# A change to a kernel

A Trainium2 kernel in Tile. Each change is traced through the code before it is run; then its result is given, and at the end why.

## The inputs

From the reference program:

~~~python
D_MODEL = 2048
BATCH = 1
SEQ = 256
DEPTH = 1
CHUNK = 64
EPS = 1e-6
HALF_STEP = 0.5
D_FF = 5632
CONV_DIM = 1024
CONV_WIDTH = 31
RET_HEADS = 4
RET_QK_DIM = 256
RET_V_DIM = 512
RET_QK = RET_HEADS * RET_QK_DIM
RET_V = RET_HEADS * RET_V_DIM
ROPE_BASE = 10000.0
N_MOD_LAYER = 9
IN_COLS = 2 * CONV_DIM + 2 * RET_QK + 2 * RET_V + 2 * D_MODEL
kernel_name = "chunk_causal_conv_retention_hybrid"
_drawn_inputs = setup_inputs
def setup_inputs(seed: int = 0) -> dict:
    key = jax.random.key(seed)
    ks = iter(jax.random.split(key, 32))
    L, D = DEPTH, D_MODEL
    def w(shape, fan_in):
        return jax.random.normal(next(ks), shape, jnp.float32) * (fan_in ** -0.5)
    def gain(shape):
        return 1.0 + 0.05 * jax.random.normal(next(ks), shape, jnp.float32)
    def bias(shape):
        return 0.02 * jax.random.normal(next(ks), shape, jnp.float32)
    return {
        "x": jax.random.normal(next(ks), (BATCH, SEQ, D), jnp.float32),
        "c": jax.random.normal(next(ks), (BATCH, D), jnp.float32),
        "ada_w": w((L, D, N_MOD_LAYER * D), D),
        "ada_b": bias((L, N_MOD_LAYER * D)),
        "ffn1_norm": gain((L, D)),
        "ffn1_w1": w((L, D, D_FF), D),
        "ffn1_w3": w((L, D, D_FF), D),
        "ffn1_w2": w((L, D_FF, D), D_FF),
        "mix_norm": gain((L, D)),
        "w_in": w((L, D, IN_COLS), D),
        "conv_dw_w": w((L, CONV_WIDTH, CONV_DIM), CONV_WIDTH),
        "conv_dw_b": bias((L, CONV_DIM)),
        "conv_ln_g": gain((L, CONV_DIM)),
        "conv_ln_b": bias((L, CONV_DIM)),
        "conv_pw_w": w((L, CONV_DIM, D), CONV_DIM),
        "ret_gn_g": gain((L, RET_V)),
        "ret_gn_b": bias((L, RET_V)),
        "ret_w_o": w((L, RET_V, D), RET_V),
        "w_out": w((L, D, D), D),
        "ffn2_norm": gain((L, D)),
        "ffn2_w1": w((L, D, D_FF), D),
        "ffn2_w3": w((L, D, D_FF), D),
        "ffn2_w2": w((L, D_FF, D), D_FF),
        "final_norm": gain((D,)),
        "ada_f_w": w((D, 2 * D), D),
        "ada_f_b": bias((2 * D,)),
    }
def setup_inputs(seed=0):
    import zlib
    import numpy as np
    out = dict(_drawn_inputs(seed))
    spreads = {}
    factors = {'ffn1_norm': 2.854,
     'conv_dw_b': 8.0,
     'conv_ln_g': 5.811,
     'conv_ln_b': 34.281,
     'ret_gn_g': 4.753,
     'ret_gn_b': 30.437,
     'ffn2_norm': 3.407}
    for name, (base, spread) in spreads.items():
        noise = np.random.default_rng([zlib.crc32(name.encode()), seed]).standard_normal(out[name].shape)
        drawn = base * np.exp(spread * noise) if base else spread * noise
        out[name] = jnp.asarray(drawn.astype(out[name].dtype))
    for name, factor in factors.items():
        out[name] = (out[name] * factor).astype(out[name].dtype)
    return out
~~~

## The kernel

This version passes the check below. Parts that the changes do not touch are left out, as marked.

~~~python
from contextlib import ExitStack
import numpy as np
import concourse.bass as bass
import concourse.tile as tile
from concourse import mybir
from concourse._compat import with_exitstack
F32 = mybir.dt.float32
F32R = mybir.dt.float32r
BF16 = mybir.dt.bfloat16
AF = mybir.ActivationFunctionType
ALU = mybir.AluOpType
P = 128
T = 256
D = 2048
ND = D // P
CONV = 1024
NC = CONV // P
TAPS = 31
PAD = TAPS - 1
H = 4
QK = 256
VD = 512
CHUNK = 64
EPS = 1e-6
S0 = 6
SETS = 4
KCUTS = [[0, 1, 6, 11, 16], [0, 2, 6, 11, 16], [0, 3, 6, 11, 16], [0, 3, 6, 11, 16]]
PACE = 0.9, 0.5
RUN_UP = 6, 5, 8, 20
GROUPS = [28, 16]
WARM = 4, 12
RAW, HI, LO = 4, 5, 5
ADA_FFN1, ADA_GATES, ADA_OUT, ADA_FFN2 = 0.7, 0.35, 0.65, 0.35
TAPS_HEADS, TAPS_GATES = 3.8, 3.2
V_N1, V_NM, V_N2, V_NF = 0, 16, 32, 48
V_AB = 64
V_FB = V_AB + 9 * ND
V_DW = V_FB + 2 * ND
V_DB = V_DW + NC * TAPS
V_LG = V_DB + NC
V_LB = V_LG + NC
V_GG = V_LB + NC
V_GB = V_GG + ND
V_ALL = V_GB + ND
@with_exitstack
def hybrid_layer(ctx, tc, xT, c, vecs, rope, decay, adaT, w13, w13s, w13t, mixs, w2g, w_ab, w_qk, w_v, w_g,
                 w_gc, w_gr, w_pw, w_o, w_out, out):
    nc = tc.nc
    V = nc.vector
    A = nc.scalar
    PE = nc.tensor
    keep = ctx.enter_context(tc.tile_pool(name="keep", bufs=1))
    wp = ctx.enter_context(tc.tile_pool(name="wp", bufs=1))
    dram = ctx.enter_context(tc.tile_pool(name="dram", bufs=1, space=bass.MemoryType.DRAM))
    psum = ctx.enter_context(tc.tile_pool(name="psum", bufs=4, space=bass.MemoryType.PSUM))
    def sb(pool, shape, name, dt=F32, tag=None, bufs=None):
        return pool.tile(shape, dt, name=name, tag=tag or name, bufs=bufs)
    def bank(name="ps"):
        return psum.tile([P, 512], F32, name=name, tag="mm", bufs=8)
    crow = sb(keep, [1, D], "crow", tag="h")
    nc.sync.dma_start(crow, c)
    vec = sb(keep, [P, V_ALL], "vec")
    x = sb(keep, [P, ND, T], "x1", tag="x")
    x_away = dram.tile([P, ND, T], F32, name="x_away")
    pin = tc.keep_in_program_order
    def raw_load(src, n):
        r = wp.tile([P, 2048], F32, name="raw", tag="raw", bufs=RAW)
        nc.sync.dma_start(r[:, :n], src)
        return r
    def ada_load(j, t):
        return raw_load(adaT[(j * ND + t) * P:(j * ND + t + 1) * P, :], D)
    first = [ada_load(1, 0)]
    pin(nc.sync.dma_start(vec, vecs))
    for t in range(0, ND, 4):
        pin(nc.sync.dma_start(x[:, t:t + 4], xT[:, t:t + 4]))
    first.append(ada_load(0, 0))
    ones = sb(keep, [P, P], "ones")
    V.memset(ones, 1.0)
    spare = sb(keep, [P, T], "spare", BF16)
    V.memset(spare, 1.0)
    def run_up(n):
        ps = bank("run_up")
        for i in range(n):
            pin(PE.matmul(ps[:, 0:T], spare[:, 0:P], spare, start=True, stop=True, skip_group_check=True))
    cb = sb(keep, [P, D], "cb")
    def cb_part(u):
        ps = bank("cb_ps")
        pin(PE.matmul(ps, ones[0:1, :], crow[:, u * 512:(u + 1) * 512], start=True, stop=True))
        pin(A.activation(cb[:, u * 512:(u + 1) * 512], ps, AF.Silu))
    mod = sb(keep, [P, 11, ND], "mod")
    half_g = sb(keep, [P, 2, ND], "half_g")
    scale = sb(keep, [P, 4, ND], "scale")
    def apart(pool, name, n):
        if name not in set_apart:
            set_apart.add(name)
            nc.gpsimd.memset(pool.tile([P, n // 4], F32, name=name, tag=name, bufs=1), 0.0)
    set_apart = set()
    def ada_reduce(j, t, r):
        b = V_AB + j * ND + t
        tc.keep_in_program_order(V.tensor_tensor_reduce(r, r, cb, 1.0, vec[:, b:b + 1], op0=ALU.mult, op1=ALU.add,
                                                        accum_out=mod[:, j, t:t + 1]))
        if j in (2, 8):
            V.tensor_scalar(half_g[:, j // 8, t:t + 1], mod[:, j, t:t + 1], 0.5, None, op0=ALU.mult)
        elif j in SCALES:
            n, vn = SCALES[j]
            set_scale(n, j, vn, t, t + 1)
    def set_scale(n, j, vn, lo=0, hi=ND):
        V.scalar_tensor_tensor(out=scale[:, n, lo:hi], in0=mod[:, j, lo:hi], scalar=1.0,
                               in1=vec[:, vn + lo:vn + hi], op0=ALU.add, op1=ALU.mult)
    SCALES = {1: (0, V_N1), 4: (1, V_NM), 7: (2, V_N2), 10: (3, V_NF)}
    ada_todo = [(j, t) for j in (2, 4, 3, 5, 7, 6, 8, 10, 9) for t in range(ND)]
    credit = [0.0]
    ada_there = []
    def ada_ahead():
        if ada_todo:
            j, t = ada_todo.pop(0)
            ada_there.append((j, t, ada_load(j, t)))
    def ada_done():
        while ada_there:
            ada_reduce(*ada_there.pop(0))
    def ada_until(j, t=ND - 1):
        while (j, t) in ada_todo:
            ada_done()
            ada_ahead()
        if (j, t) in [e[:2] for e in ada_there]:
            ada_done()
# ... lines 127 to 129 left out
    later = []
    def after(n, fn):
        later.append([n, fn])
    def tick():
        ada_done()
        credit[0] += rate["ada"]
        if credit[0] >= 1.0:
            credit[0] -= 1.0
            ada_ahead()
        taps_credit[0] += rate["taps"]
        while taps_credit[0] >= 1.0:
            taps_credit[0] -= 1.0
            if taps:
                taps.pop(0)()
        due = []
        for e in later:
            e[0] -= 1
            if e[0] <= 0:
                due.append(e)
        for e in due:
            later.remove(e)
            e[1]()
    def flush_later():
        while later:
            later.sort(key=lambda e: e[0])
            later.pop(0)[1]()
    def prep(src, nk, w, ticks=True, pinned=False):
        n = nk * w
        r = raw_load(src, n)
        hk = (nk + 1) // 2
        got = []
        for k0 in range(0, nk, hk):
            k1 = min(nk, k0 + hk)
            c0, c1 = k0 * w, k1 * w
            apart(wp, "apart_w", 64)
            hi = wp.tile([P, 1024], F32R, name="hi", tag="hi", bufs=HI)
            i = A.copy(hi[:, :c1 - c0], r[:, c0:c1])
            if pinned:
                pin(i)
            lo = wp.tile([P, 1024], F32R, name="lo", tag="lo", bufs=LO)
            apart(wp, "apart_s", 192)
            V.tensor_tensor(lo[:, :c1 - c0], r[:, c0:c1], hi[:, :c1 - c0].bitcast(F32), op=ALU.subtract)
            for k in range(k0, k1):
                b = slice((k - k0) * w, (k - k0 + 1) * w)
                got.append((hi[:, b], lo[:, b], hi))
        if ticks:
            tick()
        return got
    def mm3(o, st, mv, start, stop, skip=False):
        PE.matmul(o, st[0], mv[0], start=start, stop=False, skip_group_check=skip)
        PE.matmul(o, st[0], mv[1], start=False, stop=False, skip_group_check=skip)
        PE.matmul(o, st[1], mv[0], start=False, stop=stop, skip_group_check=skip)
    def by_halves(o, st, mv, stop=False, skip=False):
        for c in (0, P):
            PE.matmul(o[:, c:c + P], st, mv[:, c:c + P], start=False, stop=stop, skip_group_check=skip)
    def gemm(o, w, mv, k0=0, k2=None, anew=False):
        n = len(w)
        if k2 is None:
            k2 = n
        while k0 < k2:
# ... lines 190 to 201 left out
            k0 = k1
    def pair(ws, mv, anew=False):
        ps = bank()
        for u in range(2):
            gemm(ps[:, u * T:(u + 1) * T], ws[u](), mv, anew=anew and u == 0)
        return ps
    def two(ps):
        return ps.rearrange("p (u t) -> p u t", u=2)
    eps = sb(keep, [P, 1], "eps")
    V.memset(eps, EPS)
    idle = sb(keep, [P, 1], "idle")
    ssq = sb(keep, [P, 2, T], "ssq")
    def table(f, seen):
        return A.activation(idle, seen, f, bias=eps[:, 0:1], scale=0.0)
    def warm(n, mv):
        ps = bank("warm")
        for i in range(n):
            PE.matmul(ps[:, 0:P], ones, mv[:, 0:P], start=True, stop=True, skip_group_check=True)
    def rstd_from(sums, n, name, pin=lambda i: i):
        y = sb(keep, [P, T], name + "_y", tag="rs_y")
        w = sb(keep, [P, T], name + "_w", tag="rs_w")
        r = sb(keep, [P, T], name + "_r", tag="rs_r")
        pin(A.activation(y, sums, AF.Abs_reciprocal_sqrt, bias=eps[:, 0:1], scale=1.0 / n))
        pin(V.tensor_scalar(w, sums, -0.5 / n, -0.5 * EPS, op0=ALU.mult, op1=ALU.add))
        pin(V.tensor_tensor(w, w, y, op=ALU.mult))
        pin(V.tensor_tensor(w, w, y, op=ALU.mult))
        pin(V.scalar_tensor_tensor(out=r, in0=w, scalar=1.5, in1=y, op0=ALU.add, op1=ALU.mult))
        return r
    def partition_sums(parts, name):
        ps = bank(name)[:, 0:T]
        for i, p in enumerate(parts):
            PE.matmul(ps, ones, p, start=i == 0, stop=i == len(parts) - 1)
        return ps
    def new_h():
        return sb(keep, [P, ND, 2, T], "h", F32R)
    def bc(r, n):
        return r.unsqueeze(1).to_broadcast([P, n, T])
    def squares(pool, t, tag="sq", bufs=1):
        if t == 0:
            A.activation(ssq, x[:, 0:2], AF.Square)
        else:
            sq = sb(pool, [P, 2, T], "sq", tag=tag, bufs=bufs)
            A.activation(sq, x[:, t:t + 2], AF.Square)
            V.tensor_tensor(ssq, ssq, sq, op=ALU.add)
    class Stream:
        def __init__(self, pool, gate, tags=("sq", "sq1")):
            self.pool, self.gate, self.tags = pool, gate, tags
        def into_x(self, t, ps):
            V.scalar_tensor_tensor(out=x[:, t], in0=ps, scalar=self.gate[:, t:t + 1], in1=x[:, t],
                                   op0=ALU.mult, op1=ALU.add)
        def add(self, t, ps, last=True, store=False):
            for u in range(2):
                self.into_x(t + u, ps[:, u * T:(u + 1) * T])
            if last:
                squares(self.pool, t, self.tags[0])
            if store:
                nc.scalar.dma_start(x_away[:, t:t + 2], x[:, t:t + 2])
        def finish(self, ws, mv, name, store=False, more=True):
            t = ND - 2
            sq = [sb(self.pool, [P, T], "sq1", tag=self.tags[1], bufs=2) for _ in range(2)]
            ps = bank()[:, 0:T]
            gemm(ps, ws[0](), mv)
            V.tensor_tensor(ssq[:, 0], ssq[:, 0], ssq[:, 1], op=ALU.add)
            self.into_x(t, ps)
            A.activation(sq[0], x[:, t], AF.Square)
            V.tensor_tensor(sq[0], sq[0], ssq[:, 0], op=ALU.add)
            ps, sums = bank()[:, 0:T], bank(name)[:, 0:T]
            w = ws[1]()
            gemm(ps, w, mv, 0, len(w) // 2)
            PE.matmul(sums, ones, sq[0], start=True, stop=False)
            gemm(ps, w, mv, len(w) // 2)
            self.into_x(t + 1, ps)
            V.tensor_tensor(sq[1], x[:, t + 1], x[:, t + 1], op=ALU.mult)
            if more:
                warm(WARM[0], ones)
            PE.matmul(sums, ones, sq[1], start=False, stop=True)
            if more:
                warm(WARM[1], sq[1])
            if store:
                nc.scalar.dma_start(x_away[:, t:t + 2], x[:, t:t + 2])
            return rstd_from(sums, D, name)
    def modulated(pool, dst, t, r, n, j, between=None, spare="s"):
        a = sb(pool, [P, T], "xr", tag="g", bufs=2)
        V.tensor_tensor(a, x[:, t], r, op=ALU.mult)
        if between:
            between()
        if t < 2:
            A.activation(dst[:, t, 0], a, AF.Identity, bias=mod[:, j, t:t + 1], scale=scale[:, n, t:t + 1])
            f = sb(pool, [P, T], "hf", tag=spare, bufs=4 if spare == "s" else 1)
            V.tensor_scalar(f, a, scale[:, n, t:t + 1], mod[:, j, t:t + 1], op0=ALU.mult, op1=ALU.add)
            V.tensor_tensor(dst[:, t, 1], f, dst[:, t, 0].bitcast(F32), op=ALU.subtract)
            return
        A.activation(a, a, AF.Identity, bias=mod[:, j, t:t + 1], scale=scale[:, n, t:t + 1])
        A.copy(dst[:, t, 0], a)
        V.tensor_tensor(dst[:, t, 1], a, dst[:, t, 0].bitcast(F32), op=ALU.subtract)
    def normed(pool, r, n, j, spare="s"):
        dst = new_h()
        for t in range(ND):
            modulated(pool, dst, t, r, n, j, spare=spare)
        return [dst[:, t] for t in range(ND)]
    def across_first(w, h, banks):
        for b0 in range(0, 2 * S0, S0):
            for half in range(3):
                for b in range(b0, b0 + S0):
                    pin(PE.matmul(banks[b // 2][:, b % 2 * T:(b % 2 + 1) * T], w[b][half // 2], h[:, half % 2],
                                  start=b % 2 == 0 and half == 0, stop=False, skip_group_check=True))
    def across(w, h, banks, start, stop, anew=False):
        for b in range(2 * S0):
            o = banks[b // 2][:, b % 2 * T:(b % 2 + 1) * T]
            if anew and b == 0:
                PE.matmul(o, w[b][0], h[:, 0], start=start, stop=False, skip_group_check=True)
                by_halves(o, w[b][0], h[:, 1], skip=True)
                by_halves(o, w[b][1], h[:, 0], stop, True)
                continue
            mm3(o, w[b], (h[:, 0], h[:, 1]), start and b % 2 == 0, stop, skip=True)
    def prep_first(src, between):
        n = S0 * P
        r = raw_load(src, 2 * n)
        his, los = [], []
        for u in range(2):
            apart(wp, "apart_w", 64)
            his.append(wp.tile([P, 1024], F32R, name="hi", tag="hi", bufs=HI))
            pin(A.copy(his[u][:, :n], r[:, u * n:(u + 1) * n]))
            los.append(wp.tile([P, 1024], F32R, name="lo", tag="lo", bufs=LO))
            apart(wp, "apart_s", 192)
        between()
        for u in range(2):
            pin(V.tensor_tensor(los[u][:, :n], r[:, u * n:(u + 1) * n], his[u][:, :n].bitcast(F32), op=ALU.subtract))
        return [(his[u][:, b * P:(b + 1) * P], los[u][:, b * P:(b + 1) * P], his[u]) for u in range(2) for b in range(S0)]
    def side_by_side(srcs, h, ks, banks, ticks=True):
        for i, k in enumerate(ks):
            w = prep(srcs[k], 2 * S0, P, ticks)
            across(w, h[k], banks, i == 0, i == len(ks) - 1, i == 1)
    def hidden(pool, s):
        a = sb(pool, [P, T], "a", tag="s", bufs=4)
        A.activation(a, s[:, 0], AF.Silu)
        V.tensor_tensor(a, a, s[:, 1], op=ALU.mult)
        hl = sb(pool, [P, 2, T], "s2", F32R, tag="s2", bufs=GROUPS[0] + 1)
        A.copy(hl[:, 0], a)
        V.tensor_tensor(hl[:, 1], a, hl[:, 0].bitcast(F32), op=ALU.subtract)
        return hl
    def ffn(pool, i, h, s, store, name):
        f0 = 0
        for g, n in enumerate(GROUPS):
            last = g == len(GROUPS) - 1
            begun = f0 + len(s)
            for f in range(begun, f0 + n):
                ps = pair([lambda u=u: prep(w13[i, u, f], ND, P) for u in range(2)], h, f == begun)
                s.append(hidden(pool, two(ps)))
            st = Stream(pool, half_g[:, i])
            cuts = [0, n] if n <= ND else [0, n // 2, n]
            for t in range(0, ND, 2):
                if last and t == ND - 4:
                    table(AF.Abs_reciprocal_sqrt, x[:, t - 1, 0:1])
                    ada_until(9 if i else 3)
                    ada_done()
                    rate["ada"] = 0.0
                ada_until(8 if i else 2, t + 1)
                if last:
                    ada_until(10 if i else 4, t + 1)
                ws = [lambda u=u: [e for a, b in zip(cuts, cuts[1:])
                                   for e in prep(w2g[i][g][t + u, :, a * P:b * P], b - a, P)]
                      for u in range(2)]
                if last and t == ND - 2:
                    return st.finish(ws, s, name, store, i == 0)
                st.add(t, pair(ws, s, t == 0), last, last and store)
            f0 += n
            s = []
    with tc.tile_pool(name="ffn1", bufs=1) as pool:
        hh = new_h()
        sq = [sb(pool, [P, 2, T], "sq", tag="s2", bufs=GROUPS[0] + 1) for _ in range(0, ND, 2)]
        ps = bank("r0")[:, 0:T]
        def square(i, e):
            a = x[:, 2 * i:2 * i + 2]
            pin(A.activation(sq[i], a, AF.Square) if e is A else e.tensor_tensor(sq[i], a, a, op=ALU.mult))
        def join(i, j):
            pin(V.tensor_tensor(sq[i], sq[i], sq[j], op=ALU.add))
        def total(i):
            for u in range(2):
                pin(PE.matmul(ps, ones, sq[i][:, u], start=i == 0 and u == 0, stop=i == 6 and u == 1,
                              skip_group_check=True))
        run_up(RUN_UP[0])
        cb_part(0)
        cb_part(1)
        square(0, A)
        square(1, V)
        join(0, 1)
        cb_part(2)
        square(2, A)
        square(3, V)
        join(2, 3)
        join(0, 2)
        cb_part(3)
        run_up(RUN_UP[1])
        total(0)
        run_up(RUN_UP[2])
        for i in range(4, 8):
            square(i, A)
        pin(table(AF.Abs_reciprocal_sqrt, sq[7][:, 0, 0:1]))
        ada_reduce(1, 0, first[0])
        join(4, 5)
        total(4)
        join(6, 7)
        total(6)
        run_up(RUN_UP[3])
        ada_reduce(0, 0, first[1])
        r = rstd_from(ps, D, "r0", pin)
        h = [hh[:, t] for t in range(ND)]
        def unlock(half):
            t = half // 2
            if t == 0:
                if half:
                    modulated(pool, hh, t, r, 0, 0)
            elif half % 2 == 0:
                ada_reduce(1, t, ada_load(1, t))
            else:
                ada_reduce(0, t, ada_load(0, t))
                modulated(pool, hh, t, r, 0, 0)
        parts = [None] * (SETS * S0)
        s = [None] * (SETS * S0)
        locked = list(range(2 * ND))
        due = 0.0
        units = []
        for g in range(len(KCUTS[0]) - 1):
            units += [(st, k) for st in (range(SETS) if g % 2 == 0 else reversed(range(SETS)))
                      for k in range(KCUTS[st][g], KCUTS[st][g + 1])]
        visits = 0
        ahead = []
        for i, (st, k) in enumerate(units):
            while i and locked and (locked[0] <= 2 * k + 1 or due >= 1.0):
                due = max(0.0, due - 1.0)
                unlock(locked.pop(0))
            due += PACE[0] if i < 11 else PACE[1]
            begins = i == 0 or units[i - 1][0] != st
            ends = i == len(units) - 1 or units[i + 1][0] != st
            if begins:
                banks = [bank() for _ in range(S0)]
            visits += begins
            if i:
                across(ahead.pop() if ahead else prep(w13s[st, k], 2 * S0, P, False), h[k], banks, begins, ends,
                       begins and visits % 2 == 0)
            else:
                w = prep_first(w13s[0, 0], lambda: [unlock(locked.pop(0)) for _ in range(2)])
                ahead.append(prep(w13s[units[1]], 2 * S0, P, False, True))
                across_first(w, h[0], banks)
            for b in range(S0 if ends else 0):
                f = st * S0 + b
                o = two(banks[b])
                if parts[f] is None:
                    parts[f] = sb(pool, [P, 2, T], "part", tag="s2", bufs=GROUPS[0] + 1)
                    A.copy(parts[f], o)
                else:
                    V.tensor_tensor(parts[f], o, parts[f], op=ALU.add)
                if k == ND - 1:
                    s[f] = hidden(pool, parts[f])
        r = ffn(pool, 0, h, s, True, "r1")
        h = normed(pool, r, 1, 3)
    with tc.tile_pool(name="mix", bufs=1) as pool:
        y = sb(pool, [P, NC, PAD + T + 2], "y")
        V.memset(y[:, :, 0:PAD], 0.0)
        acc = sb(pool, [P, NC, T], "acc")
        og = sb(keep, [P, ND, T], "og", tag="x")
        def t512(name):
            return sb(pool, [P, 2, T], name, tag="t512", bufs=3)
        def glu(t, ps):
            g = sb(pool, [P, T], "g", bufs=2)
            A.activation(g, ps[:, T:], AF.Sigmoid)
            V.tensor_tensor(y[:, t, PAD:PAD + T], ps[:, 0:T], g, op=ALU.mult)
            dw = V_DW + t * TAPS
            def tap(k):
                if k == 0:
                    V.tensor_scalar(acc[:, t], y[:, t, 0:T], vec[:, dw:dw + 1], vec[:, V_DB + t:V_DB + t + 1],
                                    op0=ALU.mult, op1=ALU.add)
                else:
                    tc.keep_in_program_order(V.scalar_tensor_tensor(
                        out=acc[:, t], in0=y[:, t, k:k + T], scalar=vec[:, dw + k:dw + k + 1],
                        in1=acc[:, t], op0=ALU.mult, op1=ALU.add))
            taps.extend([lambda k=k: tap(k) for k in range(TAPS)])
        def normal(dst, n, name, done):
            a = sb(pool, [P, 2, T], name + "_a", tag="cs_a", bufs=1)
            V.tensor_tensor(a, dst[:, 0:2], dst[:, 2:4], op=ALU.add)
            for t in range(4, n, 2):
                V.tensor_tensor(a, a, dst[:, t:t + 2], op=ALU.add)
            def centre():
                m = sb(pool, [P, T], name + "_mean", tag="mean", bufs=1)
                A.activation(m, partition_sums([a[:, 0], a[:, 1]], name + "_m"), AF.Copy, scale=1.0 / (n * P))
                for t in range(0, n, 4):
                    V.tensor_tensor(dst[:, t:t + 4], dst[:, t:t + 4], bc(m, 4), op=ALU.subtract)
                b = sb(pool, [P, 2, T], name + "_b", tag="cs_a", bufs=1)
                A.activation(b, dst[:, 0:2], AF.Square)
                for t in range(2, n, 2):
                    q = sb(pool, [P, 2, T], name + "_q", tag="cs_q", bufs=1)
                    A.activation(q, dst[:, t:t + 2], AF.Square)
                    V.tensor_tensor(b, b, q, op=ALU.add)
                after(2, lambda: finish(b))
            def finish(b):
                r = rstd_from(partition_sums([b[:, 0], b[:, 1]], name + "_v"), n * P, name)
                for t in range(0, n, 4):
                    V.tensor_tensor(dst[:, t:t + 4], dst[:, t:t + 4], bc(r, 4), op=ALU.mult)
                done()
            after(2, centre)
        def gate(src, t):
            return pair([lambda u=u: prep(src[t + u], ND, P) for u in range(2)], h, t == 8)
        z = []
        def conv_out():
            rate["ada"] = ADA_OUT
            zs = [sb(pool, [P, NC // 2, 2, T], f"z{i}", F32R, tag="y" if i == 0 else "z1") for i in range(2)]
            for t in range(NC):
                zt = zs[t // 4][:, t % 4]
                A.activation(acc[:, t], acc[:, t], AF.Identity, bias=vec[:, V_LB + t:V_LB + t + 1],
                             scale=vec[:, V_LG + t:V_LG + t + 1])
                g = sb(pool, [P, T], "g", bufs=2)
                A.activation(g, acc[:, t], AF.Sigmoid)
                V.tensor_tensor(acc[:, t], acc[:, t], g, op=ALU.mult)
                A.copy(zt[:, 0], acc[:, t])
                V.tensor_tensor(zt[:, 1], acc[:, t], zt[:, 0].bitcast(F32), op=ALU.subtract)
                z.append(zt)
        with tc.tile_pool(name="mix1", bufs=1) as p1:
            cs = sb(p1, [P, 2, T], "cs")
            nc.sync.dma_start(cs, rope)
            def halves(src, name):
                hi = sb(p1, [P, 2, T], name + "_hi", F32R)
                lo = sb(p1, [P, 2, T], name + "_lo", F32R)
                A.copy(hi, src)
                V.tensor_tensor(lo, src, hi.bitcast(F32), op=ALU.subtract)
                return hi, lo
            def rotary(ps, name):
                a, b, f = t512("rot_a"), t512("rot_b"), t512("rot_f")
                V.tensor_tensor(a, two(ps), bc(cs[:, 0], 2), op=ALU.mult)
                V.tensor_tensor(b, two(ps), bc(cs[:, 1], 2), op=ALU.mult)
                V.tensor_tensor(f[:, 0], a[:, 0], b[:, 1], op=ALU.subtract)
                V.tensor_tensor(f[:, 1], b[:, 0], a[:, 1], op=ALU.add)
                return halves(f, name)
            def q_and_k(hd):
                got = []
                for which in range(2):
                    ps = pair([lambda u=u: prep(w_qk[which, hd, u], ND, P) for u in range(2)], h)
                    got.append(rotary(ps, "qk"[which]))
                return got
            def value(hd):
                banks = bank(), bank()
                for q in range(4):
                    w = prep(w_v[hd, q], 4, VD)
                    for k in range(4):
                        kt = q * 4 + k
                        for tb, b in enumerate(banks):
                            ts = slice(tb * P, (tb + 1) * P)
                            mm3(b, (h[kt][:, 0, ts], h[kt][:, 1, ts]), w[k], kt == 0, kt == ND - 1)
                hi = sb(p1, [P, 2, VD], "v_hi", F32R)
                lo = sb(p1, [P, 2, VD], "v_lo", F32R)
                for tb, b in enumerate(banks):
                    A.copy(hi[:, tb], b)
                    V.tensor_tensor(lo[:, tb], b, hi[:, tb].bitcast(F32), op=ALU.subtract)
                return hi, lo
            def scores(hd, qk):
                (q_hi, q_lo), (k_hi, k_lo) = qk
                dm = sb(p1, [P, 2, T], "dm", bufs=2)
                nc.sync.dma_start(dm, decay[hd])
                ps = bank()
                for m in range(2):
                    ms = slice(m * P, (m + 1) * P)
                    for d in range(2):
                        mm3(ps[:, m * T:(m + 1) * T], (k_hi[:, d, ms], k_lo[:, d, ms]),
                            (q_hi[:, d], q_lo[:, d]), d == 0, d == 1)
                apart(p1, "apart_p", 192)
                sc = t512("sc")
                V.tensor_tensor(sc, two(ps), dm, op=ALU.mult)
                return halves(sc, "p")
            def outputs(hd, v, p):
                oh = og[:, hd * 4:(hd + 1) * 4]
                for e in range(0, 4, 2):
                    ps = bank()
                    for u in range(2):
                        es = slice((e + u) * P, (e + u + 1) * P)
                        for m in range(2):
                            mm3(ps[:, u * T:(u + 1) * T], (v[0][:, m, es], v[1][:, m, es]),
                                (p[0][:, m], p[1][:, m]), m == 0, m == 1)
                    A.copy(oh[:, e:e + 2], two(ps))
                def gain():
                    for e in range(4):
                        t = hd * 4 + e
                        A.activation(oh[:, e], oh[:, e], AF.Identity, bias=vec[:, V_GB + t:V_GB + t + 1],
                                     scale=vec[:, V_GG + t:V_GG + t + 1])
                normal(oh, 4, f"gn{hd}", gain)
            rate["ada"] = 0.0
            banks = [bank() for _ in range(S0)]
            side_by_side(mixs, h, range(ND), banks)
            rate["taps"] = TAPS_HEADS
            qk = [rotary(banks[0], "q")]
            apart(p1, "apart_k", 64)
            qk.append(rotary(banks[1], "k"))
            for t in range(S0 - 2):
                glu(t, banks[2 + t])
            v = value(0)
            for hd in range(H):
                p = scores(hd, qk)
                if hd == 0:
                    for t in range(S0 - 2, NC):
                        glu(t, pair([lambda u=u: prep(w_ab[u, t], ND, P) for u in range(2)], h))
                if hd < H - 1:
                    qk = q_and_k(hd + 1)
                else:
                    ps_g = gate(w_g, 0)
                outputs(hd, v, p)
                if hd < H - 1:
                    v = value(hd + 1)
        with tc.tile_pool(name="mix2", bufs=1) as p2:
            r2 = sb(p2, [P, ND, 2, T], "r2", F32R)
            rate["ada"] = ADA_GATES
            rate["taps"] = TAPS_GATES
            def halved(dst, t, src):
                A.copy(dst[:, t:t + 2, 0], src)
                V.tensor_tensor(dst[:, t:t + 2, 1], src, dst[:, t:t + 2, 0].bitcast(F32), op=ALU.subtract)
# ... lines 615 to 671 left out
    with tc.tile_pool(name="ffn2", bufs=1) as pool:
        rate["ada"] = ADA_FFN2
        banks = [bank() for _ in range(S0)]
# ... lines 675 to 687 left out
def _blocks(w):
    k, n = w.shape
    return np.ascontiguousarray(
        w.reshape(k // P, P, n // P, P).transpose(2, 1, 0, 3).reshape(n // P, P, k))
def _cols(v):
    return np.asarray(v).reshape(-1, P).T
def _rope():
    inv = 10000.0 ** (-np.arange(0, QK, 2, dtype=np.float32) / np.float32(QK))
    ang = np.arange(T, dtype=np.float32)[None, :] * inv.astype(np.float32)[:, None]
    return np.stack([np.cos(ang), np.sin(ang)], axis=1).astype(np.float32)
def _decay():
    i = np.arange(T)
    far = np.abs(i[:, None] - i[None, :]).astype(np.float64)
    seen = (i[:, None] // CHUNK) <= (i[None, :] // CHUNK)
    out = []
    for hd in range(H):
        g = np.log(1.0 - 2.0 ** (-5.0 - hd))
        m = np.where(seen, np.exp(far * g), 0.0) * QK ** -0.5
        out.append(m.reshape(2, P, T).transpose(1, 0, 2))
    return np.ascontiguousarray(np.stack(out).astype(np.float32))
def kernel(**inputs):
# ... lines 709 to 725 left out
    first = w13[0, :, :SETS * S0].reshape(2, SETS, S0, P, ND, P)
    arrays["w13s"] = con(first.transpose(1, 4, 3, 2, 0, 5).reshape(SETS, ND, P, 2 * S0 * P))
    first = w13[1, :, :S0].reshape(2, S0, P, ND, P)
# ... lines 729 to 742 left out
    first = np.concatenate([w_in[cut[1]:cut[1] + 2], w_in[cut[2]:cut[2] + 2],
                            w_in[:2 * NC].reshape(2, NC, P, D)[:, :n].transpose(1, 0, 2, 3).reshape(2 * n, P, D)])
# ... lines 745 to 753 left out
    ap = {n: nc.dram_tensor(f"in_{n}", v.shape, mybir.dt.from_np(v.dtype), kind="ExternalInput").ap()
          for n, v in arrays.items()}
    out = nc.dram_tensor("out_0", (P, ND, T), F32, kind="ExternalOutput").ap()
# ... lines 757 to 763 left out
~~~

## The check

Each version is built for the chip and then run in the instruction-level simulator with its race detector on. The run must end, and the outputs must be finite and agree with the reference within bounds. A version can fail by a data race, a semaphore race, a deadlock, NaN or inf, wrong values, a read of memory that it has not written, or a refusal by the build. The simulator fills memory that was never written with NaN and refuses most reads of bytes that still belong to an earlier tile. Tile gives a tile its slot at its first write; tiles of one tag take their slots in the order in which the code first writes them, while other ready work may be reordered; a deadlock over slots is found when the kernel is built. The race detector takes semaphore waits and drains, with what follows from them, as order. Queue order serves between TensorE's matmuls and transposes, except in the row-tile case below; on another engine it does not order a compute instruction's write after an earlier compute instruction's read, whatever the distance. It also counts as data races, when nothing orders them, two engines on one PSUM bank and 32-partition quadrant, reads included; two matmuls from different row tiles of one tiling mode into one bank and quadrant; and two Pool instructions in which different Q7 cores both read or both write the same 16 partitions, the cores being counted from each operand's start partition. A wait on an engine's compute instruction covers its earlier compute instructions. Most reads of SBUF or PSUM bytes last written under another tensor's name are refused, padding included.

## Change 1, to the kernel above

~~~diff
--- before.py
+++ after.py
@@ -24,13 +24,14 @@
 EPS = 1e-6
 S0 = 6
 SETS = 4
-KCUTS = [[0, 1, 6, 11, 16], [0, 2, 6, 11, 16], [0, 3, 6, 11, 16], [0, 3, 6, 11, 16]]
-PACE = 0.9, 0.5
-RUN_UP = 6, 5, 8, 20
+VISITS = [(0, 0, 1), (1, 0, 1), (2, 0, 2), (3, 0, 3), (0, 1, 4), (1, 1, 5), (2, 2, 6), (3, 3, 8), (0, 4, 9), (1, 5, 11),
+          (2, 6, 12), (3, 8, 16), (0, 9, 16), (1, 11, 16), (2, 12, 16)]
+PACE = 0.65
+RUN_UP = 15, 3, 24
 GROUPS = [28, 16]
 WARM = 4, 12
 RAW, HI, LO = 4, 5, 5
-ADA_FFN1, ADA_GATES, ADA_OUT, ADA_FFN2 = 0.7, 0.35, 0.65, 0.35
+ADA_FFN1, ADA_GATES, ADA_OUT, ADA_FFN2 = 0.55, 0.45, 0.65, 0.35
 TAPS_HEADS, TAPS_GATES = 3.8, 3.2
 V_N1, V_NM, V_N2, V_NF = 0, 16, 32, 48
 V_AB = 64
@@ -57,35 +58,41 @@
         return pool.tile(shape, dt, name=name, tag=tag or name, bufs=bufs)
     def bank(name="ps"):
         return psum.tile([P, 512], F32, name=name, tag="mm", bufs=8)
-    crow = sb(keep, [1, D], "crow", tag="h")
-    nc.sync.dma_start(crow, c)
+    pin = tc.keep_in_program_order
+    ones = sb(keep, [P, P], "ones")
+    spare = sb(keep, [P, T], "spare", BF16)
+    V.memset(spare, 1.0)
+    cpad = sb(keep, [P, D], "cpad", tag="h")
+    V.memset(cpad, 0.0)
+    pin(nc.sync.dma_start(cpad[0:1, :], c))
+    V.memset(ones, 1.0)
     vec = sb(keep, [P, V_ALL], "vec")
     x = sb(keep, [P, ND, T], "x1", tag="x")
     x_away = dram.tile([P, ND, T], F32, name="x_away")
-    pin = tc.keep_in_program_order
-    def raw_load(src, n):
+    def raw_load(src, n, pieces=1):
         r = wp.tile([P, 2048], F32, name="raw", tag="raw", bufs=RAW)
-        nc.sync.dma_start(r[:, :n], src)
+        for u in range(pieces):
+            k = slice(u * n // pieces, (u + 1) * n // pieces)
+            nc.sync.dma_start(r[:, k], src[:, k])
         return r
-    def ada_load(j, t):
-        return raw_load(adaT[(j * ND + t) * P:(j * ND + t + 1) * P, :], D)
+    def ada_load(j, t, pieces=1):
+        return raw_load(adaT[(j * ND + t) * P:(j * ND + t + 1) * P, :], D, pieces)
+    def x_load(t0, t1):
+        for t in range(t0, t1, 4):
+            pin(nc.sync.dma_start(x[:, t:t + 4], xT[:, t:t + 4]))
+    x_load(0, ND // 2)
+    pin(nc.sync.dma_start(vec[:, :V_DW], vecs[:, :V_DW]))
     first = [ada_load(1, 0)]
-    pin(nc.sync.dma_start(vec, vecs))
-    for t in range(0, ND, 4):
-        pin(nc.sync.dma_start(x[:, t:t + 4], xT[:, t:t + 4]))
-    first.append(ada_load(0, 0))
-    ones = sb(keep, [P, P], "ones")
-    V.memset(ones, 1.0)
-    spare = sb(keep, [P, T], "spare", BF16)
-    V.memset(spare, 1.0)
+    x_load(ND // 2, ND)
+    first.append(ada_load(0, 0, 2))
+    up = bank("run_up")
     def run_up(n):
-        ps = bank("run_up")
         for i in range(n):
-            pin(PE.matmul(ps[:, 0:T], spare[:, 0:P], spare, start=True, stop=True, skip_group_check=True))
+            pin(PE.matmul(up[:, 0:T], spare[:, 0:P], spare, start=True, stop=True, skip_group_check=True))
     cb = sb(keep, [P, D], "cb")
     def cb_part(u):
         ps = bank("cb_ps")
-        pin(PE.matmul(ps, ones[0:1, :], crow[:, u * 512:(u + 1) * 512], start=True, stop=True))
+        pin(PE.matmul(ps, ones, cpad[:, u * 512:(u + 1) * 512], start=True, stop=True))
         pin(A.activation(cb[:, u * 512:(u + 1) * 512], ps, AF.Silu))
     mod = sb(keep, [P, 11, ND], "mod")
     half_g = sb(keep, [P, 2, ND], "half_g")
@@ -95,10 +102,15 @@
             set_apart.add(name)
             nc.gpsimd.memset(pool.tile([P, n // 4], F32, name=name, tag=name, bufs=1), 0.0)
     set_apart = set()
+    half_sum = mod[:, 10, ND - 1:]
+    def ada_piece(j, t, r, piece=0, pieces=1):
+        b = V_AB + j * ND + t
+        k = slice(piece * D // pieces, (piece + 1) * D // pieces)
+        pin(V.tensor_tensor_reduce(r[:, k], r[:, k], cb[:, k], 1.0, half_sum if piece else vec[:, b:b + 1],
+                                   op0=ALU.mult, op1=ALU.add,
+                                   accum_out=half_sum if piece < pieces - 1 else mod[:, j, t:t + 1]))
     def ada_reduce(j, t, r):
-        b = V_AB + j * ND + t
-        tc.keep_in_program_order(V.tensor_tensor_reduce(r, r, cb, 1.0, vec[:, b:b + 1], op0=ALU.mult, op1=ALU.add,
-                                                        accum_out=mod[:, j, t:t + 1]))
+        ada_piece(j, t, r)
         if j in (2, 8):
             V.tensor_scalar(half_g[:, j // 8, t:t + 1], mod[:, j, t:t + 1], 0.5, None, op0=ALU.mult)
         elif j in SCALES:
@@ -223,8 +235,8 @@
         r = sb(keep, [P, T], name + "_r", tag="rs_r")
         pin(A.activation(y, sums, AF.Abs_reciprocal_sqrt, bias=eps[:, 0:1], scale=1.0 / n))
         pin(V.tensor_scalar(w, sums, -0.5 / n, -0.5 * EPS, op0=ALU.mult, op1=ALU.add))
-        pin(V.tensor_tensor(w, w, y, op=ALU.mult))
-        pin(V.tensor_tensor(w, w, y, op=ALU.mult))
+        pin(A.activation(r, y, AF.Square))
+        pin(V.tensor_tensor(w, w, r, op=ALU.mult))
         pin(V.scalar_tensor_tensor(out=r, in0=w, scalar=1.5, in1=y, op0=ALU.add, op1=ALU.mult))
         return r
     def partition_sums(parts, name):
@@ -300,23 +312,22 @@
             modulated(pool, dst, t, r, n, j, spare=spare)
         return [dst[:, t] for t in range(ND)]
     def across_first(w, h, banks):
-        for b0 in range(0, 2 * S0, S0):
-            for half in range(3):
-                for b in range(b0, b0 + S0):
-                    pin(PE.matmul(banks[b // 2][:, b % 2 * T:(b % 2 + 1) * T], w[b][half // 2], h[:, half % 2],
-                                  start=b % 2 == 0 and half == 0, stop=False, skip_group_check=True))
+        for half in range(3):
+            for b in range(2 * S0):
+                pin(PE.matmul(banks[b // 2][:, b % 2 * T:(b % 2 + 1) * T], w[b][half // 2], h[:, half % 2],
+                              start=b % 2 == 0 and half == 0, stop=False, skip_group_check=True))
     def across(w, h, banks, start, stop, anew=False):
         for b in range(2 * S0):
             o = banks[b // 2][:, b % 2 * T:(b % 2 + 1) * T]
             if anew and b == 0:
-                PE.matmul(o, w[b][0], h[:, 0], start=start, stop=False, skip_group_check=True)
-                by_halves(o, w[b][0], h[:, 1], skip=True)
-                by_halves(o, w[b][1], h[:, 0], stop, True)
+                for half in range(2):
+                    by_halves(o, w[b][0], h[:, half], skip=True)
+                PE.matmul(o, w[b][1], h[:, 0], start=False, stop=stop, skip_group_check=True)
                 continue
-            mm3(o, w[b], (h[:, 0], h[:, 1]), start and b % 2 == 0, stop, skip=True)
+            mm3(o, w[b], (h[:, 0], h[:, 1]), start and (stop or b % 2 == 0), stop, skip=True)
     def prep_first(src, between):
         n = S0 * P
-        r = raw_load(src, 2 * n)
+        r = raw_load(src, 2 * n, 2)
         his, los = [], []
         for u in range(2):
             apart(wp, "apart_w", 64)
@@ -370,7 +381,7 @@
     with tc.tile_pool(name="ffn1", bufs=1) as pool:
         hh = new_h()
         sq = [sb(pool, [P, 2, T], "sq", tag="s2", bufs=GROUPS[0] + 1) for _ in range(0, ND, 2)]
-        ps = bank("r0")[:, 0:T]
+        sums = bank("r0")[:, 0:T]
         def square(i, e):
             a = x[:, 2 * i:2 * i + 2]
             pin(A.activation(sq[i], a, AF.Square) if e is A else e.tensor_tensor(sq[i], a, a, op=ALU.mult))
@@ -378,34 +389,31 @@
             pin(V.tensor_tensor(sq[i], sq[i], sq[j], op=ALU.add))
         def total(i):
             for u in range(2):
-                pin(PE.matmul(ps, ones, sq[i][:, u], start=i == 0 and u == 0, stop=i == 6 and u == 1,
+                pin(PE.matmul(sums, ones, sq[i][:, u], start=i == 0 and u == 0, stop=i == 7 and u == 1,
                               skip_group_check=True))
         run_up(RUN_UP[0])
         cb_part(0)
-        cb_part(1)
         square(0, A)
         square(1, V)
+        cb_part(1)
         join(0, 1)
         cb_part(2)
         square(2, A)
         square(3, V)
+        cb_part(3)
         join(2, 3)
         join(0, 2)
-        cb_part(3)
-        run_up(RUN_UP[1])
+        pin(table(AF.Abs_reciprocal_sqrt, cb[:, D - 1:D]))
         total(0)
+        ada_reduce(1, 0, first[0])
+        for i in range(4, 8):
+            run_up(RUN_UP[1])
+            square(i, A)
+            total(i)
+        for u in range(2):
+            ada_piece(0, 0, first[1], u, 2)
+        r = rstd_from(sums, D, "r0", pin)
         run_up(RUN_UP[2])
-        for i in range(4, 8):
-            square(i, A)
-        pin(table(AF.Abs_reciprocal_sqrt, sq[7][:, 0, 0:1]))
-        ada_reduce(1, 0, first[0])
-        join(4, 5)
-        total(4)
-        join(6, 7)
-        total(6)
-        run_up(RUN_UP[3])
-        ada_reduce(0, 0, first[1])
-        r = rstd_from(ps, D, "r0", pin)
         h = [hh[:, t] for t in range(ND)]
         def unlock(half):
             t = half // 2
@@ -421,29 +429,30 @@
         s = [None] * (SETS * S0)
         locked = list(range(2 * ND))
         due = 0.0
-        units = []
-        for g in range(len(KCUTS[0]) - 1):
-            units += [(st, k) for st in (range(SETS) if g % 2 == 0 else reversed(range(SETS)))
-                      for k in range(KCUTS[st][g], KCUTS[st][g + 1])]
+        units = [(st, k) for st, k0, k1 in VISITS for k in range(k0, k1)]
         visits = 0
-        ahead = []
+        second = False
         for i, (st, k) in enumerate(units):
+            due += PACE
             while i and locked and (locked[0] <= 2 * k + 1 or due >= 1.0):
                 due = max(0.0, due - 1.0)
                 unlock(locked.pop(0))
-            due += PACE[0] if i < 11 else PACE[1]
             begins = i == 0 or units[i - 1][0] != st
             ends = i == len(units) - 1 or units[i + 1][0] != st
             if begins:
                 banks = [bank() for _ in range(S0)]
             visits += begins
-            if i:
-                across(ahead.pop() if ahead else prep(w13s[st, k], 2 * S0, P, False), h[k], banks, begins, ends,
-                       begins and visits % 2 == 0)
+            if not i:
+                w = prep_first(w13s[0, 0], lambda: [unlock(locked.pop(0)) for _ in range(2)])
+                nc.sync.dma_start(vec[:, V_DW:], vecs[:, V_DW:])
+                ahead = prep(w13s[units[1]], 2 * S0, P, False, True)
+                across_first(w, h[0], banks)
             else:
-                w = prep_first(w13s[0, 0], lambda: [unlock(locked.pop(0)) for _ in range(2)])
-                ahead.append(prep(w13s[units[1]], 2 * S0, P, False, True))
-                across_first(w, h[0], banks)
+                w, ahead = ahead or prep(w13s[st, k], 2 * S0, P, False), None
+                across(w, h[k], banks, begins, ends, second and not begins and visits % 2 == 0)
+            second = begins
+            if not locked:
+                tick()
             for b in range(S0 if ends else 0):
                 f = st * S0 + b
                 o = two(banks[b])
@@ -477,29 +486,38 @@
                         out=acc[:, t], in0=y[:, t, k:k + T], scalar=vec[:, dw + k:dw + k + 1],
                         in1=acc[:, t], op0=ALU.mult, op1=ALU.add))
             taps.extend([lambda k=k: tap(k) for k in range(TAPS)])
-        def normal(dst, n, name, done):
-            a = sb(pool, [P, 2, T], name + "_a", tag="cs_a", bufs=1)
-            V.tensor_tensor(a, dst[:, 0:2], dst[:, 2:4], op=ALU.add)
-            for t in range(4, n, 2):
-                V.tensor_tensor(a, a, dst[:, t:t + 2], op=ALU.add)
-            def centre():
+        def joined(b):
+            V.tensor_tensor(b[:, 0], b[:, 0], b[:, 1], op=ALU.add)
+            return [b[:, 0]]
+        def normal(dst, n, name, done, centred=False):
+            def mean():
+                a = sb(pool, [P, 2, T], name + "_a", tag="cs_a", bufs=1)
+                V.tensor_tensor(a, dst[:, 0:2], dst[:, 2:4], op=ALU.add)
+                for t in range(4, n, 2):
+                    V.tensor_tensor(a, a, dst[:, t:t + 2], op=ALU.add)
+                a = joined(a)
+                after(2, lambda: centre(a))
+            def centre(a):
                 m = sb(pool, [P, T], name + "_mean", tag="mean", bufs=1)
-                A.activation(m, partition_sums([a[:, 0], a[:, 1]], name + "_m"), AF.Copy, scale=1.0 / (n * P))
+                A.activation(m, partition_sums(a, name + "_m"), AF.Copy, scale=1.0 / (n * P))
                 for t in range(0, n, 4):
                     V.tensor_tensor(dst[:, t:t + 4], dst[:, t:t + 4], bc(m, 4), op=ALU.subtract)
+                variance()
+            def variance():
                 b = sb(pool, [P, 2, T], name + "_b", tag="cs_a", bufs=1)
                 A.activation(b, dst[:, 0:2], AF.Square)
                 for t in range(2, n, 2):
                     q = sb(pool, [P, 2, T], name + "_q", tag="cs_q", bufs=1)
                     A.activation(q, dst[:, t:t + 2], AF.Square)
                     V.tensor_tensor(b, b, q, op=ALU.add)
+                b = joined(b)
                 after(2, lambda: finish(b))
             def finish(b):
-                r = rstd_from(partition_sums([b[:, 0], b[:, 1]], name + "_v"), n * P, name)
+                r = rstd_from(partition_sums(b, name + "_v"), n * P, name)
                 for t in range(0, n, 4):
                     V.tensor_tensor(dst[:, t:t + 4], dst[:, t:t + 4], bc(r, 4), op=ALU.mult)
                 done()
-            after(2, centre)
+            (variance if centred else mean)()
         def gate(src, t):
             return pair([lambda u=u: prep(src[t + u], ND, P) for u in range(2)], h, t == 8)
         z = []
@@ -549,9 +567,13 @@
                             mm3(b, (h[kt][:, 0, ts], h[kt][:, 1, ts]), w[k], kt == 0, kt == ND - 1)
                 hi = sb(p1, [P, 2, VD], "v_hi", F32R)
                 lo = sb(p1, [P, 2, VD], "v_lo", F32R)
+                m = sb(p1, [P, 2, 2], "v_mean", bufs=2)
                 for tb, b in enumerate(banks):
-                    A.copy(hi[:, tb], b)
-                    V.tensor_tensor(lo[:, tb], b, hi[:, tb].bitcast(F32), op=ALU.subtract)
+                    A.activation(t512("v_all"), two(b), AF.Copy, accum_out=m[:, 0, tb:tb + 1])
+                    A.activation(m[:, 1, tb:tb + 1], m[:, 0, tb:tb + 1], AF.Copy, scale=-1.0 / VD)
+                    A.activation(hi[:, tb], b, AF.Identity, bias=m[:, 1, tb:tb + 1])
+                    V.scalar_tensor_tensor(out=lo[:, tb], in0=b, scalar=m[:, 1, tb:tb + 1],
+                                           in1=hi[:, tb].bitcast(F32), op0=ALU.add, op1=ALU.subtract)
                 return hi, lo
             def scores(hd, qk):
                 (q_hi, q_lo), (k_hi, k_lo) = qk
@@ -563,7 +585,7 @@
                     for d in range(2):
                         mm3(ps[:, m * T:(m + 1) * T], (k_hi[:, d, ms], k_lo[:, d, ms]),
                             (q_hi[:, d], q_lo[:, d]), d == 0, d == 1)
-                apart(p1, "apart_p", 192)
+                apart(p1, "apart_p", 128)
                 sc = t512("sc")
                 V.tensor_tensor(sc, two(ps), dm, op=ALU.mult)
                 return halves(sc, "p")
@@ -582,7 +604,7 @@
                         t = hd * 4 + e
                         A.activation(oh[:, e], oh[:, e], AF.Identity, bias=vec[:, V_GB + t:V_GB + t + 1],
                                      scale=vec[:, V_GG + t:V_GG + t + 1])
-                normal(oh, 4, f"gn{hd}", gain)
+                normal(oh, 4, f"gn{hd}", gain, centred=True)
             rate["ada"] = 0.0
             banks = [bank() for _ in range(S0)]
             side_by_side(mixs, h, range(ND), banks)
~~~

### Trace

1. Hunks in order.
- Constants: `VISITS` replaces `KCUTS`; `PACE`, `RUN_UP` and two ada rates change.
- Start: `cpad` [P, D] on tag "h" replaces `crow`. `ones` and `spare` move up. `raw_load` takes pieces, `vec` loads in two parts, and one bank `up` serves all run-ups.
- `ada_piece`, with scratch `half_sum` = `mod[:, 10, 15:]`.
- `rstd_from`: ScalarE writes y² into `r`.
- `across_first`, `across`: matmul order and start flags. `prep_first`: two pieces.
- ffn1 head: new order of squares and totals, bank `sums`. Unit loop: `VISITS`, `second`, `tick()`, late `vec` DMA.
- `normal`: `joined`, `mean`, `variance`, `centred`.
- `value`: row mean removed through `v_mean` and a t512 tile `v_all`. `apart_p` goes from 192 to 128, and heads call `normal` with `centred=True`.

2. `VISITS` coverage. Set 0: 0-1, 1-4, 4-9, 9-16. Set 1: 0-1, 1-5, 5-11, 11-16. Set 2: 0-2, 2-6, 6-12, 12-16. Set 3: 0-3, 3-8, 8-16. Each set sees k 0 to 15 once, 64 units in all. Neighbouring visits never share `st`, so `begins` and `ends` mark every edge. `k == ND - 1` occurs at the end of the last visit of each set, so all 24 `s[f]` are made.

3. Is `h[k]` ready at each unit? `while i and locked and (locked[0] <= 2 * k + 1 or due >= 1.0)` pops until `locked[0] > 2k+1`. At i=1, k=0, due is 1.3, so half 2 goes. At i=3, unit (2,1), half 3 is forced. At i=47, unit (3,15), the list is emptied at the latest. Every k is modulated before its matmuls are written.

4. `cpad`: `V.memset(cpad, 0.0)`, then `dma_start(cpad[0:1, :], c)`, then `PE.matmul(ps, ones, cpad[...])`. ones.T @ cpad adds row 0 and 127 zero rows, which broadcasts c. Rows 1 to 127 come from the memset, so no NaN enters. `hh` takes tag "h" at its first write, after the four matmuls release `cpad`, and only written slices of `hh` are read.

5. `vec` parts: V_FB = 64+144 = 208 and V_DW = 240. The largest ada column is 64+10*16+15 = 239, inside the first DMA; norm columns are under 64. Columns from 240 (taps, conv and group gains) are first read in the mix phase. `vec[:, V_DW:]` is issued at unit 0, long before.

6. Pieces: `src[:, k]` needs a 2-D source. `adaT[rows, :]` and `w13s[0,0]` ([P, 1536]) are. The cut for the latter is 768, the same as `u * n` in `prep_first`. The `ada_load(0,0,2)` cut is 1024, matching `ada_piece`. Other sources are prepared in `kernel`, partly left out; those seen have P rows by n columns.

7. `ada_piece(0, 0, first[1], u, 2)`: piece 0 starts from `vec[:, b]` and accumulates into `half_sum`. Piece 1 starts from `half_sum` and ends in `mod[:, 0, 0]`. Does a same-engine read see a stale scalar? The Trainium skill (VectorE) says it does without a semaphore, but both accesses are named operands on one tile, so a wait is generated. The real `mod[:, 10, 15]` is written by the last j=10 reduce, much later. With `pieces=1` the call equals the old one.

8. Banks at the start: `up`, cb0 to cb3 and `sums` are six of eight. The cb banks are freed by Silu. `up` is last written by `run_up(24)`, and `sums` is last read by `rstd_from`, both before `across_first` in code. PE's pinned order is the code order and nothing earlier on PE needs a later release, so there is no cycle. Run-up start flags clear bits only in `up`'s bank, never in `sums`.

9. Sum of squares: `sq[0]` holds pairs 0 to 3, and `total(4..7)` add each remaining pair. Start comes at i=0,u=0 and stop at i=7,u=1. All eight pairs are counted once. `table(..., cb[:, D - 1:D])` reads a column that `cb_part(3)` wrote; `eps` has its memset earlier.

10. `rstd_from`: w = -0.5(s/n + eps), r = y², w = w·r, r = (w+1.5)·y. This is the old formula. `r` now takes its "rs_r" slot two instructions earlier, but the old tile's readers all come earlier in code. With pins, the A order is y then r, and the V order is w, w·r, final; each wait points backwards.

11. `across_first`: half 0 writes all twelve outputs, with start on even b only. Odd b finds its bits cleared and overwrites. Halves 1 and 2 accumulate w0·h1 and w1·h0. No later start hits these banks before evacuation.

12. `across` with start and stop both true, unit (1,0): b=0 finishes three matmuls, then b=1 uses start in the same bank. Does that destroy b=0? The Trainium skill (PSUM) says `first_mm` clears bits, not data, over the bank, and b=0 has no matmul left. When start is true and stop false, odd b has no start, so the next unit still accumulates.

13. The `anew` branch now has no start at all. `second and not begins` keeps it to the second unit of a visit, and `side_by_side` passes it at `i == 1`. The products are w0·h0, w0·h1 and w1·h0, complete and all adding. Correct.

14. `w, ahead = ahead or prep(...), None` parses as a pair. `ahead` is a non-empty list at i=1 for unit (1,0), then None.

15. Tag "s2", 29 slots: eight `sq` and 24 `part` in order; the last parts reuse `sq` slots whose totals are done. Each `hidden` then frees one part before it takes one slot, a peak of 24. Group 0 later reaches 28. No starvation.

16. Tag "raw", 4 slots: first, first, w13s[0,0], ahead, then `ada_load(1,1)`, which reuses a slot released by `ada_reduce(1,0)`. With `tick()` one ada tile stays outstanding until the next tick, leaving three. About 17 ticks at 0.55 load some nine tiles of j=2, and `ada_until` covers the remainder in `ffn`. Ada demands in the left-out mix lines cannot be traced; `ADA_GATES` rises there.

17. `normal`: `joined` folds b[:,1] into b[:,0], and `partition_sums` runs one matmul with start and stop. "cs_a" has one slot: `variance` writes b after `centre`'s matmul has read a. For heads, b lives until `finish`, two ticks on; `value(hd + 1)` has four ticks, so it is free by the next head. For the last head the reader is reached later without needing the new tile.

18. `centred=True`: is the mean really zero? `value` banks hold [token, 512] of one head. `accum_out` sums the 512, `scale=-1.0 / VD` gives the negative mean, and hi and lo split b+m. An output is a weighted sum over tokens of zero-mean rows, so its mean over the head's 512 features is zero up to rounding. Variance is unchanged.

19. Operand legality: `scalar_tensor_tensor` has one PSUM tensor (b), an SBUF scalar [P,1] and `hi` in SBUF. The Trainium skill (ScalarE tables) says the accumulator output adds fp32 results along the free dim and takes PSUM operands. `v_all` is written, never read, and frees its t512 slot at once. ScalarE and VectorE both read bank b; same-bank pairs are serialized.

20. Space: `v_mean` is two slots of 16 bytes, padded to 32 each, thus 64; `apart_p` drops 64. p1 does not grow.

21. Weighing: no fault was found on the printed lines. The riskiest new access is the ScalarE accumulator into `m[:, 0, tb]`, read back as a scaled bias. It closes because `m[:, 0, tb:tb + 1]` is written by `accum_out=m[:, 0, tb:tb + 1]`, and `m[:, 1, tb:tb + 1]` is then written from it by the `scale=-1.0 / VD` line, each before use. What stays open is the left-out mix code and how the builder takes that accumulator form. The forecast is a pass.

Verdict before the run: it passes the check (chance of passing: 86 in 100).

### Result

The version passed the check.

## Why change 1 passed

A near version read memory that it had not written, or went out of bounds:

~~~text
RuntimeError: Attempt to read data for psum tensor ps_295 (id: 13) accessed memory that's potentially conflicting with
  - r0_107 (line 60, id: 2)
~~~

From that version to this one:

~~~diff
--- before.py
+++ after.py
@@ -450,5 +450,5 @@
             else:
                 w, ahead = ahead or prep(w13s[st, k], 2 * S0, P, False), None
-                across(w, h[k], banks, begins, ends, second and visits % 2 == 0)
+                across(w, h[k], banks, begins, ends, second and not begins and visits % 2 == 0)
             second = begins
             if not locked:
~~~

The weak place is the `anew` branch of `across`, which after the change carries no start flag: `by_halves` always passes `start=False`, and the last matmul says `start=False`. It is safe only on banks that the same visit has already started.

`second` remembers that the previous unit began a visit. `VISITS` opens with two one-unit visits, `(0, 0, 1)` and `(1, 0, 1)`. At unit (1,0), `second` is therefore True, `visits` is 2 and `begins` is True. The near condition `second and visits % 2 == 0` sent this unit into the branch, so for b=0 the first matmul on fresh banks had no start. The Trainium skill (PSUM) gives the rule: a matmul without `first_mm` adds wherever the written bit is still set.

The near message names a `ps` tensor against `r0_107`. The `sums` matmuls wrote the first 256 columns of r0's bank, the same columns as b=0. Likely `ps_295` is the first bank of visit 2, in r0's old slot; the message names the two tensors but not the matmul. `not begins` sends unit (1,0) to `mm3` with start true. It is the only affected unit: visit 3 also follows a one-unit visit, but its count is odd.

On a chip. No chip run of this version is shown, and a pass in the simulator leaves that open.

The trace in hindsight. The forecast was right. Step 13 decided it: `second and not begins` keeps the start-less branch to "the second unit of a visit". It did not note that the one-unit visit makes `second` True at unit (1,0), and step 21 ranked the accumulator in `value` as the riskiest access instead.

Step 16 is off: "About 17 ticks". By the pace of 0.65, 30 halves are out at i=46 (0.65 × 47 = 30.55), so 18 ticks run, i=46 to 63. The nine loads still hold if the initial rate is `ADA_FFN1`.

Steps 6, 16 and 17 lean on left-out lines. The pass settles, for the simulator, the accumulator form and the left-out mix code.

To carry over. When a matmul branch loses its start flag, list every unit whose condition reaches it, including visits only one unit long, and check that the same banks were already started in that visit.
